# A change to a kernel

A Trainium2 kernel in Tile. Each change is traced through the code before it is run; then its result is given, and at the end why.

## The inputs

From the reference program:

~~~python
D_MODEL = 1024
BATCH = 1
SEQ = 1024
DEPTH = 1
N_META = 16
CHUNK = 64
PAD_FRONT = CHUNK - N_META
N_BRANCH = 3
BRANCH_WIDTH = D_MODEL
NORM_EPS = 1e-6
DT_MIN = 0.001
DT_MAX = 0.1
SSD_HEAD_DIM = 64
SSD_HEADS = BRANCH_WIDTH // SSD_HEAD_DIM
SSD_WIDTH = SSD_HEADS * SSD_HEAD_DIM
SSD_GROUPS = 2
SSD_STATE = 128
SSD_CONV = 4
SSD_XBC = SSD_WIDTH + 2 * SSD_GROUPS * SSD_STATE
SC_WIDTH = BRANCH_WIDTH
SC_CONV = 3
DN_HEAD_DIM = 128
DN_HEADS = BRANCH_WIDTH // DN_HEAD_DIM
DN_WIDTH = DN_HEADS * DN_HEAD_DIM
DN_CONV = 4
IN_SIZES = (
    SSD_WIDTH,
    SSD_XBC,
    SSD_HEADS,
    SC_WIDTH,
    SC_WIDTH,
    SC_WIDTH,
    SC_WIDTH,
    3 * DN_WIDTH,
    DN_WIDTH,
    DN_HEADS,
    DN_HEADS,
    N_BRANCH * D_MODEL,
)
IN_WIDTH = sum(IN_SIZES)
kernel_name = "hybrid_ssd_shortconv_gdn_block"
_first_inputs = setup_inputs
_narrow_inputs = setup_inputs
~~~

The reference program's inputs, by name, type and shape:

~~~text
x: float32 [1, 1024, 1024]
meta_tokens: float32 [16, 1024]
norm_pre: float32 [1, 1024]
norm_post: float32 [1, 1024]
w_in: float32 [1, 1024, 13856]
ssd_conv_w: float32 [1, 4, 1536]
ssd_conv_b: float32 [1, 1536]
ssd_dt_bias: float32 [1, 16]
ssd_a_log: float32 [1, 16]
ssd_d: float32 [1, 16]
ssd_norm: float32 [1, 1024]
sc_conv_w: float32 [1, 3, 1024]
dn_conv_w: float32 [1, 4, 3072]
dn_dt_bias: float32 [1, 8]
dn_a_log: float32 [1, 8]
dn_norm: float32 [1, 128]
w_branch: float32 [1, 3, 1024, 1024]
w_out: float32 [1, 1024, 1024]
~~~

## The kernel

This version passes the check below. Parts that the changes do not touch are left out, as marked.

~~~python
from contextlib import ExitStack
import concourse.bass as bass
import concourse.tile as tile
from concourse import mybir
from concourse.masks import make_identity
from concourse._compat import with_exitstack
F32 = mybir.dt.float32
F32R = mybir.dt.float32r
F16 = mybir.dt.float16
AF = mybir.ActivationFunctionType
ALU = mybir.AluOpType
PSUM = bass.MemoryType.PSUM
DRAM = bass.MemoryType.DRAM
P = 128
D = 1024
KT = D // P
SEQ = 1024
META = 16
TK = META + SEQ
HALO = 4
XO, XW = 48, 1088
HALF = 512
EPS = 1e-6
NCH = 1 + SEQ // P
C_SZ, C_SX, C_SB, C_SC, C_DT = 0, 1024, 2048, 2304, 2560
C_CB, C_CC, C_CH, C_CG = 2576, 3600, 4624, 5648
C_Q, C_K, C_V, C_DZ = 6672, 7696, 8720, 9744
C_DB, C_DA, C_G = 10768, 10776, 10784
SSD_H, DN_H = 16, 8
NDEC = SSD_H + DN_H
NSM = NDEC + DN_H
LEVELS = 7
PS_DENSE, PS_MIX = 3, 4
ORDER = (2, 1, 0)
HK = KT // 2
GAPS = {"sm": 1.0, 8: 2.3, 7: 2.0, 6: 1.75, 5: 1.45, "s0": 2.0, "sd": 2.4, "sx": 2.0, "sg": 2.0, "sl": 2.6}
class Block:
    def __init__(self, i, l, n, t0, c0):
        self.i, self.l, self.n, self.t0, self.c0 = i, l, n, t0, c0
        self.w = l * n
        self.toks = slice(t0, t0 + l * n)
        self.outs = slice(t0 - META, t0 - META + l * n)
        self.chunks = slice(c0, c0 + n)
        self.levels = l.bit_length() - 1
    def tok(self, j):
        return slice(self.t0 + j * self.l, self.t0 + (j + 1) * self.l)
    def out(self, j):
        return slice(self.t0 - META + j * self.l, self.t0 - META + (j + 1) * self.l)
    def col(self, j):
        return slice(j * self.l, (j + 1) * self.l)
    def split(self, ap):
        return ap.rearrange("p (c f) -> p c f", c=self.n)
# ... lines 53 to 55 left out
BLOCKS = (B0, B1, B2)
BIG = (B1, B2)
def three(t0):
    n = TK - t0
    b = n // 6 * 2
    return [(t0, n - 2 * b), (t0 + n - 2 * b, b), (t0 + n - b, b)]
TWO = [(META, HALF), (META + HALF, HALF)]
# ... lines 63 to 68 left out
):
    nc = tc.nc
    V, A, GP, PE, DMA = nc.vector, nc.scalar, nc.gpsimd, nc.tensor, nc.sync
    w_in, w_branch, w_out = w_in[0], w_branch[0], w_out[0]
    x, out = x[0], out[0]
    def hand_pool(name, bufs=1, **kw):
        st = ExitStack()
        return st.enter_context(tc.tile_pool(name=name, bufs=bufs, reuse_waits="tile", **kw)), st
    pers = ctx.enter_context(tc.tile_pool(name="pers", bufs=1))
# ... lines 78 to 81 left out
    dram = ctx.enter_context(tc.tile_pool(name="dram", bufs=1, space=DRAM))
    def mt(name):
        return psm.tile([P, 512], F32, tag="m", name=name)
    y_sd = [dram.tile([P, SEQ], F32, name=f"y_sd{i}") for i in range(KT)]
    cum_d = dram.tile([NDEC, TK], F32, name="cum_d")
    OPS = ("11", "n21", "t2", "t3", "t1", "t4", "22")
    opd = {s: {o: dram.tile([P, HK, HALF], F32, name=f"{s}_{o}") for o in OPS}
           for s in ("x", "dn", "sc", "sd", "wo")}
    conv = {(i, j): dram.tile([P, HK, HALF], F32, name=f"conv{i}{j}") for i in range(2) for j in range(2)}
    def quarters(s, i, j):
        return [opd[s][n] for n in {(0, 0): ("11",), (0, 1): ("t1", "t3"), (1, 0): ("n21",), (1, 1): ("22",)}[i, j]]
    def background(eng, *args, **kw):
        tc.keep_in_program_order(eng.dma_start(*args, **kw))
    def sums(s, straight=None):
        o = dict(opd[s], **(straight or {}))
        for dst, a, b in (("t1", None, "11"), ("t3", None, "22"), ("t2", "t1", "22"), ("t4", "t2", "n21")):
            if a:
                background(GP, o[dst], o[a])
                yield 0
            background(GP, o[dst], o[b], accum_op=ALU.add, max_dma_last_dim=2048)
            yield 0
    rin_d = [dram.tile([1, SEQ], F32, name=f"rin_d{g}") for g in range(2)]
    ident = pers.tile([P, P], F32, name="ident")
    make_identity(nc, ident)
    eps = pers.tile([P, 1], F32, name="eps")
    V.memset(eps, EPS)
    warm = pers.tile([P, 1], F32, name="warm")
    A.activation(warm, eps, AF.Sqrt)
    snw = pers.tile([P, KT], F32, name="snw")
    nsnw = pers.tile([P, KT], F32, name="nsnw")
    xh, xl = (xp.tile([P, KT, XW], F32R, name=n, align_bytes=256)[:, :, XO:XO + TK] for n in ("xh", "xl"))
    jobs, raws, splits = [], {}, {}
    def load_raw(i):
        if i < len(jobs) and i not in raws:
            raw = wp.tile([P, KT, P], F32, tag="wraw", name=f"raw{i}")
            DMA.dma_start(raw, jobs[i][0].rearrange("(k p) f -> p k f", p=P))
            raws[i] = raw
    def split(i):
        if i < len(jobs) and i not in splits:
            load_raw(i)
            w = wp.tile([P, 2, KT, P], F32R, tag="w", name=f"w{i}")
            wh, wl = w[:, 0], w[:, 1]
            A.copy(wh, raws[i])
            V.tensor_tensor(wl, raws[i], wh.bitcast(F32), ALU.subtract)
            splits[i] = (wh, wl)
    def run_jobs(i0, i1):
        for i in range(i0, i1):
            split(i)
            load_raw(i + 1)
            w = splits.pop(i)
            for n, cost in enumerate(jobs[i][1](w)):
                if n == 10:
                    split(i + 1)
                    load_raw(i + 2)
                yield cost
    def dense(w, rh, rl, groups, use, m=P, name="d"):
        wh, wl = w
        for gi, (c0, n) in enumerate(groups):
            ps = psd.tile([P, 512], F32, tag="d", name=f"{name}{gi}")
# ... lines 141 to 149 left out
            yield 3 * n
    def weave(mix, n_dense, gap):
        i0 = weave.done
        weave.done = i0 + n_dense
# ... lines 154 to 163 left out
        for _ in stream:
# ... lines 165 to 168 left out
    gain = pool.tile([P, D], F32, name="gain", tag="sca", bufs=1)
    ntile = (TK + P - 1) // P
    def norm_load(i):
        n = min(P, TK - i * P)
        xt = pool.tile([P, D], F32, name=f"xt{i}", tag="tm", bufs=3)
        if i == 0:
            DMA.dma_start(xt[META:], x[0:P - META, :])
            DMA.dma_start(xt[:META], meta)
            GP.dma_start(gain, norm_pre.broadcast_to([P, D]))
        else:
            DMA.dma_start(xt[:n], x[i * P - META:i * P - META + n, :])
        return xt, n
    def norm_tile(i, xt, n):
        sq = pool.tile([P, D], F32, name=f"sq{i}", tag="zT", bufs=2)
        rs = pool.tile([P, 1], F32, name=f"rs{i}", tag="rs", bufs=3)
# ... lines 184 to 199 left out
    identh = cst.tile([P, P], F16, name="identh")
    tri = cst.tile([P, P], F32, name="tri")
    masks = cst.tile([P, LEVELS, P], F16, name="masks")
    cols = cst.tile([P, 256], F32, name="cols")
    dcol = cst.tile([P, KT], F32, name="dcol")
    cmean = cst.tile([P, P], F32, name="cmean")
    cmeanr = cst.tile([P, P], F32R, name="cmeanr")
    eps2 = cst.tile([P, 1], F32, name="eps2")
    ndnw = cst.tile([P, 1], F32, name="ndnw")
    def constants():
# ... lines 210 to 213 left out
        GP.affine_select(out=tri, in_=tri, pattern=[[1, P]], compare_op=ALU.is_ge, fill=0.0, base=0,
                         channel_multiplier=-1)
        V.tensor_copy(identh, ident)
        for n in range(LEVELS):
            m = 1 << n
            nb = P // (2 * m)
            mk0 = pool.tile([P, P], F32, tag="R", name=f"mk{n}", bufs=2)
# ... lines 221 to 230 left out
        rows0 = pool.tile([P, P], F32, tag="vn", name="rows0", bufs=2)
        rows1 = pool.tile([P, P], F32, tag="vn", name="rows1", bufs=2)
# ... lines 233 to 250 left out
    def dn_cw(k, t):
        c = k * 24 + t
        return cols[:, c:c + 1]
    def sc_cw(k, t):
        c = 96 + k * 8 + t
        return cols[:, c:c + 1]
    def sd_cw(k, t):
        c = 128 + k * 12 + t
        return cols[:, c:c + 1]
    def sd_cb(t):
        return cols[:, 176 + t:177 + t]
    dnw = cols[:, 196:197]
    dt_tm = cst.tile([P, NCH, SSD_H], F32, name="dt_tm")
    beta = cst.tile([P, NCH, DN_H], F32, name="beta")
    nbeta = cst.tile([P, NCH, DN_H], F32, name="nbeta")
    ncum = cst.tile([P, NCH, NDEC], F32, name="ncum")
    necum = cst.tile([P, NCH, NDEC], F32, name="necum")
    edec = cst.tile([P, NCH, NDEC], F32, name="edec")
    etot = cst.tile([P, NCH, NDEC], F32, name="etot")
    sm_parts = {}
    def scalars_load():
        wraw = pool.tile([P, KT, NSM], F32, name="smw", tag="AH128", bufs=2)
        for c0, o0, n in ((C_DT, 0, SSD_H), (C_DA, SSD_H, DN_H), (C_DB, NDEC, DN_H)):
            DMA.dma_start(wraw[:, :, o0:o0 + n], w_in[:, c0:c0 + n].rearrange("(k p) f -> p k f", p=P))
        bias = pool.tile([P, NSM], F32, name="smbias", tag="S", bufs=2)
# ... lines 276 to 278 left out
        alog = pool.tile([P, NDEC], F32, name="alog", tag="S", bufs=2)
        DMA.dma_start(alog[:, 0:SSD_H], ssd_a_log.broadcast_to([P, SSD_H]))
        DMA.dma_start(alog[:, SSD_H:NDEC], dn_a_log.broadcast_to([P, DN_H]))
        swa = pool.tile([P, KT, 2, NSM], F32R, name="swa", tag="XU128", bufs=2)
        swb = pool.tile([P, KT, 2, NSM], F32R, name="swb", tag="XU128", bufs=2)
# ... lines 284 to 287 left out
        sp = pool.tile([2 * NSM, TK], F32, name="sproj", tag="vT", bufs=1)
        add2 = pool.tile([2 * NSM, NSM], F32, name="add2", tag="vn", bufs=2)
        V.tensor_tensor(add2, ident[:2 * NSM, 0:NSM], ident[:2 * NSM, NSM:2 * NSM], ALU.add)
        sm_parts.update(bias=bias, alog=alog, sp=sp, add2=add2)
        def products():
            for gi, (c0, n) in enumerate(three(0)):
                o = psd.tile([P, 512], F32, tag="d", name=f"sm{gi}")[:2 * NSM, :n]
                for k in range(KT):
                    PE.matmul(o, lhsT=swa[:, k].rearrange("p a f -> p (a f)"), rhs=xh[:, k, c0:c0 + n],
                              start=k == 0, stop=False)
                    PE.matmul(o, lhsT=swb[:, k].rearrange("p a f -> p (a f)"), rhs=xl[:, k, c0:c0 + n],
                              start=False, stop=k == KT - 1)
                    if k < KT - 1:
                        yield 2 * n
                A.copy(sp[:, c0:c0 + n], o)
                yield 2 * n
        return products()
    def scalars():
        bias, alog, sp, add2 = (sm_parts[n] for n in ("bias", "alog", "sp", "add2"))
        def t(name, tag, dt=F32):
            return pool.tile([P, NCH, NDEC], dt, name=name, tag=tag + "128", bufs=2)
        ps = mt("smt")
# ... lines 310 to 313 left out
        v = pool.tile([P, NCH, NSM], F32, name="smv", tag="F128", bufs=2)
# ... lines 315 to 322 left out
        ea = pool.tile([P, NDEC], F32, name="smea", tag="vn", bufs=2)
        A.activation(e, vd, AF.Abs)
        A.activation(e, e, AF.Exp, scale=-1.0)
# ... lines 326 to 365 left out
    def big(name, tag, bufs, n=TK):
        return pool.tile([P, n], F32, name=name, tag=tag, bufs=bufs)
    def tmp(name, n=TK + HALO):
        return pool.tile([P, n], F32, name=name, tag="t", bufs=5)
    def tmaj(name):
        return pool.tile([P, NCH, P], F32, name=name, tag="tm", bufs=3)
    def sq_mat(b, name, tag, bufs, dt=F32):
        return pool.tile([b.l, b.n, b.l], dt, name=f"{name}_{b.i}", tag=f"{tag}{b.l}", bufs=bufs)
    def conv_job(cw, dst, t0, name, bias=None):
        def go(w):
            raw = tmp(name + "raw")
# ... lines 377 to 391 left out
        return go
    def act_job(dst, name, fn=AF.Silu):
        def go(w):
            yield from dense(w, xh, xl, TWO,
                             lambda o, c0, n: A.activation(dst[:, c0 - META:c0 - META + n], o, fn), name=name)
        return go
    def lazy(col, fn):
        jobs.append((w_in[:, col:col + P], fn))
    def cum_row(hd, name):
        r = tmp(name)
        DMA.dma_start(r[:, :TK], cum_d[hd:hd + 1, :].broadcast_to([P, TK]))
        return r
    def decay(row, hd, b, name):
        f = sq_mat(b, name, "F", 2)
        V.tensor_tensor(f, b.split(row[:b.l, b.toks]), ncum[:b.l, b.chunks, hd:hd + 1].broadcast_to([b.l, b.n, b.l]),
                        ALU.add)
        GP.affine_select(out=f, in_=f, pattern=[[0, b.n], [1, b.l]], compare_op=ALU.is_ge, fill=-30000.0, base=0,
                         channel_multiplier=-1)
        A.activation(f, f, AF.Exp)
        return f
    def to_tm(src, b, name, t0=0):
        ps = mt(f"{name}{b.i}")
        for j in range(b.n):
            tk = b.tok(j)
            PE.transpose(ps[:b.l, j * P:(j + 1) * P], src[:, tk.start - t0:tk.stop - t0], ident)
        return ps[:b.l, :b.n * P].rearrange("p (c f) -> p c f", f=P)
    def dn_jobs(h, tiles):
        n = f"dn{h}"
        def k(w):
            kq = tiles["kq"] = pool.tile([P, 2, TK], F32, name=n + "kq", tag="kq", bufs=2)
            tiles["k"], tiles["q"] = kq[:, 0, :], kq[:, 1, META:]
            yield from conv_job(lambda i: dn_cw(i, 8 + h), tiles["k"], 0, n + "k")(w)
        def q(w):
            yield from conv_job(lambda i: dn_cw(i, h), tiles["q"], META, n + "q")(w)
        def z(w):
            tiles["z"] = big(n + "z", "zT", 2, SEQ)
            yield from act_job(tiles["z"], n + "z")(w)
        def v(w):
            tiles["v"] = big(n + "v", "vT", 1)
            yield from conv_job(lambda i: dn_cw(i, 16 + h), tiles["v"], 0, n + "v")(w)
        lazy(C_K + h * P, k)
        lazy(C_Q + h * P, q)
        lazy(C_DZ + h * P, z)
        lazy(C_V + h * P, v)
    def dn_mix(h, tiles):
        qT, kT, vT, zT = (tiles[c] for c in "qkvz")
# ... lines 438 to 443 left out
        rn = pool.tile([P, NCH], F32, name=n + "rn", tag="rn", bufs=2)
# ... lines 445 to 453 left out
        A.activation(rn, rn, AF.Sqrt, bias=eps)
# ... lines 455 to 471 left out
        PT, Y, AH, AL, XU = {}, {}, {}, {}, {}
        def idb(b):
            return identh[:b.l, None, :b.l].broadcast_to([b.l, b.n, b.l])
        for b in BLOCKS:
# ... lines 476 to 499 left out
            XU[b] = pool.tile([b.l, 2 * b.w + b.l], F16, name=f"{n}XU{b.i}", tag=f"XU{b.l}", bufs=2)
            yield 1500
        def U(b):
            return b.split(XU[b][:, 0:b.w])
        def X(b):
            return b.split(XU[b][:, b.w:2 * b.w])
        def parity(ap, m, odd):
            return ap.rearrange("p (q h i) -> p q h i", h=2, i=m)[:, :, odd, :]
        def both(b, m):
            pair = XU[b][:, 0:2 * (b.w + m)].rearrange("p (u r) -> p u r", u=2)[:, :, 0:b.w]
            return pair.rearrange("p u (q h i) -> p u q h i", h=2, i=m)[:, :, :, 0, :]
        def masked(b, lv):
            c = sq_mat(b, f"{n}C{lv}", "C", 4, F16)
            V.tensor_tensor(c, AH[b], masks[:b.l, lv:lv + 1, :b.l].broadcast_to([b.l, b.n, b.l]), ALU.mult)
            return c
        C = {b: masked(b, 0) for b in BLOCKS}
# ... lines 516 to 523 left out
        for lv in range(1, LEVELS):
            m = 1 << lv
            todo = [b for b in BLOCKS if lv < b.levels]
            Z = {}
            bank = None
            for b in todo:
# ... lines 530 to 533 left out
                for j in range(b.n):
                    PE.matmul(pz[:, j * b.l // 2:(j + 1) * b.l // 2], lhsT=C[b][:, j, :],
                              rhs=parity(U(b)[:, j, :], m, 0), start=True, stop=True)
                z = Z[b] = sq_mat(b, f"{n}Z{lv}", "Z", 2, F16)
                zf = z.rearrange("p c l -> p (c l)")
                GP.memset(parity(zf, m, 1), 0.0)
                A.copy(parity(zf, m, 0), pz.rearrange("p (q i) -> p q i", i=m))
                if lv + 1 < b.levels:
                    C[b] = masked(b, lv + 1)
            yield 2000
            for b in todo:
                hw = b.w // 2
                pux = mt(f"{n}u{lv}_{b.i}")
                for u in range(2):
                    for j in range(b.n):
                        o = pux[:b.l, u * hw + j * b.l // 2:u * hw + (j + 1) * b.l // 2]
                        lhs, rhs = (X(b), Z[b]) if u == 0 else (Z[b], X(b))
                        PE.matmul(o, lhsT=lhs[:, j, :], rhs=parity(rhs[:, j, :], m, u), start=True, stop=True)
                xu = both(b, m)
                V.tensor_tensor(xu, pux[:b.l, :b.w].rearrange("p (u q i) -> p u q i", u=2, i=m), xu, ALU.add)
            yield 2200
        E = {}
        for b in BLOCKS:
            pr = mt(f"{n}e{b.i}")
            for j in range(b.n):
                PE.matmul(pr[:b.l, b.col(j)], lhsT=AH[b][:, j, :], rhs=U(b)[:, j, :], start=True, stop=False)
                PE.matmul(pr[:b.l, b.col(j)], lhsT=AL[b][:, j, :], rhs=U(b)[:, j, :], start=False, stop=True)
            iu = sq_mat(b, n + "iu", "C", 4, F16)
            V.tensor_tensor(iu, idb(b), U(b), ALU.subtract)
            E[b] = sq_mat(b, n + "E", "Z", 2, F16)
            V.tensor_tensor(E[b], b.split(pr[:b.l, :b.w]), iu, ALU.add)
        yield 2000
        for b in BLOCKS:
            py = mt(f"{n}y{b.i}")
            for j in range(b.n):
                PE.matmul(py[:b.l, b.col(j)], lhsT=E[b][:, j, :], rhs=X(b)[:, j, :], start=True, stop=True)
            Y[b] = sq_mat(b, n + "Y", "Y", 2)
            V.tensor_tensor(Y[b], b.split(py[:b.l, :b.w]), X(b), ALU.add)
        yield 2000
        A.activation(ec, ec, AF.Exp)
        V.tensor_tensor(ec, qT[:, :SEQ], ec, ALU.mult)
        A.activation(qT[:, :SEQ], qT[:, :SEQ], AF.Square, scale=P * EPS ** 0.5)
        S = None
        tail = []
        for b in BLOCKS:
            po = None if b is B0 else psm.tile([P, 512], F32, tag="o", name=f"{n}o{b.i}", bufs=1)
            for j in range(b.n):
                c = b.c0 + j
                if S is None:
                    R = vtm[:b.l, c, :]
                else:
                    pks = mt(f"{n}ks{c}")
                    PE.matmul(pks[:b.l, :P], lhsT=kT[:, b.tok(j)], rhs=S, start=True, stop=True)
                    R = pool.tile([P, P], F32, name=f"{n}R{c}", tag="R", bufs=2)
                    V.scalar_tensor_tensor(R, pks[:, :P], necum[:, c, hd:hd + 1], vtm[:, c, :], ALU.mult, ALU.add)
                    yield 1000
                pvn = mt(f"{n}pn{c}")
                PE.matmul(pvn[:b.l, :P], lhsT=Y[b][:, j, :], rhs=R, start=True, stop=True)
                vn = pool.tile([P, P], F32, name=f"{n}vn{c}", tag="vn", bufs=2)
                A.mul(vn[:b.l], pvn[:b.l, :P], beta[:b.l, c, h:h + 1])
                yield 1000
                Sn = None
                if c < NCH - 1:
                    psu = mt(f"{n}su{c}")
                    PE.matmul(psu[:, :P], lhsT=kd[:b.l, c, :], rhs=vn[:b.l], start=True, stop=True)
                    Sn = pool.tile([P, P], F32, name=f"{n}S{c}", tag="S", bufs=2)
                    if S is None:
# ... lines 601 to 603 left out
                if b is not B0:
                    oo = po[:, j * P:(j + 1) * P]
                    PE.matmul(oo, lhsT=S, rhs=ec[:, b.out(j)], start=True, stop=False)
                    PE.matmul(oo, lhsT=vn, rhs=PT[b][:, j, :], start=False, stop=True)
                S = Sn
                yield 1000
            if b is B0:
                continue
            osq = pool.tile([P, HALF], F32, name=f"{n}osq{b.i}", tag="An128", bufs=2)
            A.activation(osq, po, AF.Square)
            GP.tensor_tensor(osq, osq, qT[:, b.outs], ALU.add)
            oh = pool.tile([P, HALF], F32R, name=f"{n}oh{b.i}", tag="PT128", bufs=2)
            A.copy(oh, osq)
            ol = pool.tile([P, HALF], F32R, name=f"{n}ol{b.i}", tag="ol", bufs=2)
            GP.tensor_tensor(ol, osq, oh.bitcast(F32), ALU.subtract)
            V.scalar_tensor_tensor(zT[:, b.outs], po, dnw if h // HK == b.i - 1 else ndnw, zT[:, b.outs],
                                   ALU.mult, ALU.mult)
            tail.append((b, osq, oh, ol))
        yield 4500
        for b, osq, oh, ol in tail:
            pm = mt(f"{n}ms{b.i}")
            PE.matmul(pm, lhsT=cmeanr, rhs=oh, start=True, stop=False)
            PE.matmul(pm, lhsT=cmeanr, rhs=ol, start=False, stop=True)
            A.activation(osq, pm, AF.Sqrt, bias=eps2)
            V.reciprocal(osq, osq)
            V.tensor_tensor(zT[:, b.outs], zT[:, b.outs], osq, ALU.mult)
            yield 1500
        for j in range(2):
            for dst in quarters("dn", h // HK, j):
                DMA.dma_start(dst[:, h % HK, :], zT[:, j * HALF:(j + 1) * HALF])
    def sc_jobs(t):
        n = f"sc{t}"
        tl = {}
        h0 = META - 2
        def c(w):
            tl["c"] = tmp(n + "c")
            yield from dense(w, xh, xl, three(h0), lambda o, c0, m: A.copy(tl["c"][:, c0:c0 + m], o), name=n + "c")
        def hh(w):
            ch = tl["c"]
            yield from dense(w, xh, xl, three(h0),
                             lambda o, c0, m: V.tensor_tensor(ch[:, c0:c0 + m], o, ch[:, c0:c0 + m], ALU.mult),
                             name=n + "h")
            acc = tl["a"] = big(n + "a", "sca", 1, SEQ)
            V.tensor_scalar(acc, ch[:, h0:h0 + SEQ], sc_cw(0, t), None, ALU.mult)
            for k in range(1, 3):
                V.scalar_tensor_tensor(acc, ch[:, h0 + k:h0 + k + SEQ], sc_cw(k, t), acc, ALU.mult, ALU.add)
        def g(w):
            gs = tmp(n + "g")
            yield from act_job(gs, n + "g")(w)
            V.tensor_tensor(tl["a"], tl["a"], gs[:, :SEQ], ALU.mult)
            for j in range(2):
                (GP if t == KT - 1 else DMA).dma_start(conv[t // HK, j][:, t % HK, :], tl["a"][:, j * HALF:(j + 1) * HALF])
        return (C_CC + t * P, c), (C_CH + t * P, hh), (C_CG + t * P, g)
    pairs = {}
    def pair(i):
        if i not in pairs:
            pairs[i] = pool.tile([P, 2, TK], F32, name=f"pair{i}", tag="kq", bufs=2)
        return pairs[i]
    def sdg_jobs(g, grp):
        n = f"sg{g}"
        def bj(w):
            grp["B"] = big(n + "B", "vT", 1)
            yield from conv_job(lambda i: sd_cw(i, 8 + g), grp["B"], 0, n + "B", sd_cb(8 + g))(w)
        def cj(w):
            grp["C"] = pair(g)[:, 0, :]
            yield from conv_job(lambda i: sd_cw(i, 10 + g), grp["C"], META, n + "C", sd_cb(10 + g))(w)
        lazy(C_SB + g * P, bj)
        lazy(C_SC + g * P, cj)
    def sd_jobs(t, tiles):
        n = f"sd{t}"
        def xj(w):
            tiles["x"] = pair(t % 2)[:, 1, :]
            yield from conv_job(lambda i: sd_cw(i, t), tiles["x"], 0, n + "x", sd_cb(t))(w)
        def zj(w):
            tiles["z"] = big(n + "z", "zT", 2, SEQ)
            tiles["r"] = [cum_row(2 * t + a, f"{n}r{a}") for a in range(2)]
            yield from act_job(tiles["z"], n + "z")(w)
        lazy(C_SX + t * P, xj)
        lazy(C_SZ + t * P, zj)
    def sdg_mix(g, grp):
        n = f"sg{g}"
        BT, CT = grp["B"], grp["C"]
        Btm = grp["Btm"] = tmaj(n + "Btm")
        cb = grp["cb"] = {}
        for b in BLOCKS:
            pb = to_tm(BT, b, n + "pb")
            A.copy(Btm[:b.l, b.chunks, :], pb)
            yield 1000
            if b is B0:
                continue
            pc = mt(f"{n}cb{b.i}")
            for j in range(b.n):
                PE.matmul(pc[:, b.col(j)], lhsT=BT[:, b.tok(j)], rhs=CT[:, b.out(j)], start=True, stop=True)
            cb[b] = sq_mat(b, n + "cb", "An", 2)
            A.copy(cb[b], b.split(pc))
            yield 750
    def sd_mix(t, grp, tiles):
# ... lines 701 to 704 left out
        if t % 4 == 0:
            grp["sqa"] = {b: pool.tile([P, b.w], F32, name=f"sqa{t}_{b.i}", tag="Y128", bufs=2) for b in BIG}
        sqa = grp["sqa"]
        rows = tiles["r"]
        ec = rows[0][:, META:TK]
        xd, xw = tmaj(n + "xd"), tmaj(n + "xw")
        def per_head(src, b):
            return src[:b.l, b.chunks, h0:h0 + 2].unsqueeze(3).broadcast_to([b.l, b.n, 2, 64])
        def heads(ap):
            return ap.rearrange("p c (a b) -> p c a b", a=2)
        H = {b: pool.tile([P, b.n, P], F32, name=f"{n}H{b.i}", tag="XU128", bufs=2) for b in BIG}
        for b in BLOCKS:
# ... lines 717 to 720 left out
            yield 800 if b is B0 else 1600
            psu = mt(f"{n}su{b.i}")
            for j in range(b.n):
                c = b.c0 + j
                if c == NCH - 1:
                    continue
                PE.matmul(psu[:, j * P:(j + 1) * P], lhsT=Btm[:b.l, c, :], rhs=xw[:b.l, c, :], start=True, stop=True)
            for j in range(b.n):
                c = b.c0 + j
                if c == NCH - 1:
                    continue
# ... lines 732 to 734 left out
                else:
                    for a in range(2):
                        sl = slice(a * 64, (a + 1) * 64)
                        V.scalar_tensor_tensor(Hn[:, sl], H[b][:, j, sl], etot[:, c, h0 + a:h0 + a + 1],
                                               psu[:, j * P + a * 64:j * P + (a + 1) * 64], ALU.mult, ALU.add)
            if b is not B0:
                G = []
                for a in range(2):
                    f = decay(rows[a], h0 + a, b, f"{n}F{a}")
                    A.activation(ec[a * 64:(a + 1) * 64, b.outs], rows[a][a * 64:(a + 1) * 64, b.toks], AF.Exp)
                    V.tensor_tensor(f, f, cb[b], ALU.mult)
                    G.append(f)
                    yield 2600
                po = psm.tile([P, 512], F32, tag="o", name=f"{n}o{b.i}", bufs=1)
                for j in range(b.n):
                    PE.matmul(po[:, b.col(j)], lhsT=H[b][:, j, :], rhs=CT[:, b.out(j)], start=True, stop=True)
            if b is B0:
                continue
            pdg = mt(f"{n}dg{b.i}")
            for j in range(b.n):
                for a in range(2):
                    sl = slice(a * 64, (a + 1) * 64)
                    PE.matmul(pdg[sl, b.col(j)], lhsT=xd[:, b.c0 + j, sl], rhs=G[a][:, j, :], start=True, stop=True)
            V.tensor_tensor(ec[:, b.outs], po, ec[:, b.outs], ALU.mult)
            V.scalar_tensor_tensor(xT[:, b.toks], xT[:, b.toks], dcol[:, t:t + 1], pdg, ALU.mult, ALU.add)
            V.tensor_tensor(xT[:, b.toks], xT[:, b.toks], ec[:, b.outs], ALU.add)
            V.tensor_tensor(zT[:, b.outs], xT[:, b.toks], zT[:, b.outs], ALU.mult)
            yield 600
        A.dma_start(y_sd[t], zT)
        for b in BIG:
            if t % 4 == 0:
                A.activation(sqa[b], zT[:, b.outs], AF.Square)
            else:
                sq = pool.tile([P, b.w], F32, name=f"{n}sq{b.i}", tag="PT128", bufs=2)
                A.activation(sq, zT[:, b.outs], AF.Square)
                V.tensor_tensor(sqa[b], sqa[b], sq, ALU.add)
        if t % 4 == 3:
            yield 3000
            for b in BIG:
                ps = mt(f"{n}ms{b.i}")
                sh = pool.tile([P, b.w], F32R, name=f"{n}sh{b.i}", tag="PT128", bufs=2)
                A.copy(sh, sqa[b])
                sl = pool.tile([P, b.w], F32R, name=f"{n}sl{b.i}", tag="ol", bufs=2)
                V.tensor_tensor(sl, sqa[b], sh.bitcast(F32), ALU.subtract)
                PE.matmul(ps, lhsT=cmeanr, rhs=sh, start=True, stop=False)
                PE.matmul(ps, lhsT=cmeanr, rhs=sl, start=False, stop=True)
                A.activation(sqa[b], ps, AF.Sqrt, bias=eps, scale=P / 512)
                V.reciprocal(sqa[b][0:1, :], sqa[b][0:1, :])
                A.dma_start(rin_d[t // 4][:, b.outs], sqa[b][0:1, :])
    def right_x():
        for i in range(2):
            for j in range(2):
                ts = slice(META + j * HALF, META + (j + 1) * HALF)
                for u in range(2):
                    ks = slice(i * HK + 2 * u, i * HK + 2 * u + 2)
                    t = tmp(f"xr{i}{j}{u}")[:, :SEQ].rearrange("p (k t) -> p k t", k=2)
                    h, l = xh[:, ks, ts].bitcast(F32), xl[:, ks, ts].bitcast(F32)
                    if i == j:
                        V.tensor_tensor(t, h, l, ALU.add)
                    else:
                        V.scalar_tensor_tensor(t, h, -1.0, l, ALU.mult, ALU.subtract)
                    for dst in quarters("x", i, j):
                        background(A, dst[:, 2 * u:2 * u + 2, :], t)
                    yield 0
    def turns(*gens):
        gens = list(gens)
        while gens:
            for g in list(gens):
                if next(g, None) is None:
                    gens.remove(g)
                else:
                    yield 0
    wo_straight = {n: w_out[i * HALF:(i + 1) * HALF, i * HALF:(i + 1) * HALF].rearrange("(k p) f -> p k f", p=P)
                   for i, n in enumerate(("11", "22"))}
    def right_wo():
        for i in range(2):
            for u in range(2):
                rows = w_out[(i * HK + 2 * u) * P:(i * HK + 2 * u + 2) * P, (1 - i) * HALF:(2 - i) * HALF]
                t = tmp(f"won{i}{u}")[:, :SEQ].rearrange("p (k t) -> p k t", k=2)
                background(DMA, t, rows.rearrange("(k p) f -> p k f", p=P))
                yield 0
                A.mul(t, t, -1.0)
                for dst in quarters("wo", i, 1 - i):
                    background(A, dst[:, 2 * u:2 * u + 2, :], t)
                yield 0
    dnt = [{} for _ in range(DN_H)]
    sdt = [{} for _ in range(KT)]
    grps = [{}, {}]
    plan = []
    def slot(kind, mix, *fns):
        n0 = len(jobs)
        for f in fns:
            f()
        plan.append((kind, mix, len(jobs) - n0))
    def chain(*gens):
        for g in gens:
            yield from g()
    sc = iter([f for t in range(KT) for f in sc_jobs(t)])
    def sc_next(n):
        for _ in range(n):
            lazy(*next(sc))
    def beside(main, side, every):
        for n, want in enumerate(main()):
            yield want
            if n % every == every - 1:
                next(side, None)
    pause = lambda n: (0 for _ in range(n))
    early = (lambda: (yield from chain(right_x, lambda: turns(sums("x"), right_wo()),
                                       lambda: turns(sums("wo", wo_straight), pause(6)))))()
    late = sums("dn")
    slot("dn", None, lambda: dn_jobs(0, dnt[0]))
    for h, n in enumerate((3, 3, 2, 3, 2, 3, 2, 3)):
        fs = [lambda h=h: dn_jobs(h + 1, dnt[h + 1])] if h < DN_H - 1 else [
            lambda: sdg_jobs(0, grps[0]), lambda: sd_jobs(0, sdt[0])]
        slot(4 + n, lambda h=h: beside(lambda: dn_mix(h, dnt[h]), early, 9), *fs, lambda n=n: sc_next(n))
    for t in range(KT):
        g = t // 4
        gens = ([lambda g=g: sdg_mix(g, grps[g])] if t % 4 == 0 else []) + [
            lambda t=t, g=g: sd_mix(t, grps[g], sdt[t])]
        mix = lambda gens=gens: beside(lambda: chain(*gens), late, 9)
        fs = []
        if t == 3:
            fs.append(lambda: sdg_jobs(1, grps[1]))
        fs.append((lambda t=t: sd_jobs(t + 1, sdt[t + 1])) if t < KT - 1 else lambda: sc_next(3))
        kind = {0: "s0", 3: "sx", 4: "sg", KT - 1: "sl"}.get(t, "sd")
        slot(kind, mix, *fs)
    tiles0 = [norm_load(i) for i in range(3)]
    smd = scalars_load()
    load_raw(0)
    first = run_jobs(0, 1)
    def take(gen, n):
        for _ in range(n):
            next(gen, None)
# ... lines 868 to 876 left out
    for _ in first:
        pass
    weave.done = 1
    plan[0] = ("sm", scalars(), plan[0][2] - 1)
    for kind, mix, n in plan:
        weave(mix() if callable(mix) else mix, n, GAPS[kind])
    wk_st.close()
    cst_st.close()
# ... lines 885 to 887 left out
    c1 = ctx.enter_context(tc.tile_pool(name="c1", bufs=1, reuse_waits="tile"))
    psc = ctx.enter_context(tc.tile_pool(name="psc", bufs=2, space=PSUM, reuse_waits="tile"))
    c2 = []
    PAIRS = 4
    SUB, ADD = ALU.subtract, ALU.add
    def block(tag):
        return c1.tile([P, HK, HALF], F32, name=tag + "_", tag=tag)
    spare = {}
    def ring(tag, shape, dt, bufs=4):
        spare[tag] = [c1.tile(list(shape), dt, name=f"{tag}_{n}", tag=tag, bufs=bufs) for n in range(bufs)]
    def take_tile(tag, shape, dt, name, bufs=4):
        return spare[tag].pop(0) if spare.get(tag) else c1.tile(list(shape), dt, name=name, tag=tag, bufs=bufs)
    def bank(tag):
        return psc.tile([P, 2, HALF], F32, tag=tag, name="p" + tag)
    def cols_of(src, c0=0):
        def load(t, i, j):
            DMA.dma_start(t, src[i * HALF:(i + 1) * HALF, c0 + j * HALF:c0 + (j + 1) * HALF].rearrange(
                "(k p) f -> p k f", p=P))
        return load
    groups = []
    merged, gate = {}, {}
    class Group:
        def __init__(self, kind, b):
            self.n, self.kind, self.b = len(groups), kind, b
            self.blk, self.raw, self.t, self.w, self.ps, self.st = {}, {}, {}, {}, {}, {}
            self.wsrc = {"g": cols_of(w_in, C_G + b * D), "b": cols_of(w_branch[b]), "cg": cols_of(w_in, C_CG),
                         "cb": cols_of(w_in, C_CB)}.get(kind)
            self.ops = opd[("sd", "sc", "dn")[b] if kind == "b" else "x"]
            if kind == "o":
                self.ops = dict(opd["wo"], **wo_straight)
        def load(self, *tags):
            for tag in tags:
                i, j = int(tag[1]) - 1, int(tag[2]) - 1
                if self.kind == "o":
                    self.blk[tag] = merged[j, i]
                else:
                    if self.n or tag not in self.blk:
                        self.blk[tag] = block(tag)
                    self.wsrc(self.blk[tag], j, i)
    POST = ("cb",)
# ... lines 928 to 935 left out
    def wk(t, u):
        return t[:, :, u * 256:(u + 1) * 256]
    NEG = (1, 4, 5)
    BANK = "yzyyzyz"
    LEFT = ("a11", "a12", "s2", "a21", "a11", "a22", "a12")
    def from_stream(g, ph):
        return g.n == 0 and ph < 2
    def t_load(g, ph):
        if from_stream(g, ph):
            return
        for u in range(2):
            t = g.raw[ph, u] = take_tile("tr", (P, 2, HALF), F32, f"tr{g.n}_{ph}{u}")
            DMA.dma_start(t, g.ops[OPS[ph]][:, 2 * u:2 * u + 2, :])
    def t_prep(g, ph, u):
        if from_stream(g, ph):
            ks, ts = slice(ph * HK + 2 * u, ph * HK + 2 * u + 2), slice(META, META + HALF)
            g.t[ph, u] = xh[:, ks, ts], xl[:, ks, ts]
            return
        h = take_tile("th", (P, 2, HALF), F32R, f"th{g.n}_{ph}{u}")
        l = c1.tile([P, 2, HALF], F32R, name=f"tl{g.n}_{ph}{u}", tag="tl", bufs=4)
        src = g.raw.pop((ph, u))
        A.copy(h, src)
        V.tensor_tensor(l, src, h.bitcast(F32), SUB)
        g.t[ph, u] = h, l
    def w_prep(g, ph, u):
        k = g.blk
        if ph == 2:
            if u == 0 and g.n:
                k["s2"] = block("s2")
            V.tensor_tensor(wk(k["s2"], u), wk(k["a22"], u), wk(k["a21"], u), SUB)
        src = wk(k[LEFT[ph]], u)
        w = c1.tile([P, 2, HK, 256], F32R, name=f"w{g.n}_{ph}{u}", tag="w", bufs=3)
        if ph in NEG and not from_stream(g, ph):
            A.mul(w[:, 0], src, -1.0)
            V.scalar_tensor_tensor(w[:, 1], src, -1.0, w[:, 0].bitcast(F32), ALU.mult, SUB)
        else:
            A.copy(w[:, 0], src)
            V.tensor_tensor(w[:, 1], src, w[:, 0].bitcast(F32), SUB)
        g.w[ph, u] = w
    def left_sum(g, dst, x, y, op):
        k = g.blk
        for u in range(2):
            V.tensor_tensor(wk(k[dst], u), wk(k[x], u), wk(k[y], u), op)
    def product(g, ph, q):
        u = q // 2
        fresh = ph in (0, 4) or (g.n, ph) == (0, 1)
        if fresh and q % 2 == 0:
            g.ps[BANK[ph], u] = bank(BANK[ph])
        o = g.ps[BANK[ph], u][:, q % 2, :]
        w = g.w[ph, u]
        cs = slice((q % 2) * P, (q % 2 + 1) * P)
        for k in range(HK):
            th, tl = g.t[ph, k // 2]
            r1, r2 = th[:, k % 2, :], tl[:, k % 2, :]
            PE.matmul(o, lhsT=w[:, 0, k, cs], rhs=r1, start=fresh and k == 0, stop=False, skip_group_check=not fresh)
            PE.matmul(o, lhsT=w[:, 0, k, cs], rhs=r2, start=False, stop=False, skip_group_check=not fresh)
            PE.matmul(o, lhsT=w[:, 1, k, cs], rhs=r1, start=False, stop=k == HK - 1, skip_group_check=not fresh)
    def passing(g, ph, u):
        if ph == 0 and g.n:
            g.ps["z", u] = bank("z")
            A.copy(g.ps["z", u], g.ps["y", u])
        elif ph in (0, 2, 3):
            t = g.st[ph, u] = c1.tile([P, 2, HALF], F32, tag=f"u{ph or 3}", name=f"u{ph}_{g.n}{u}", bufs=2)
            A.copy(t, g.ps["y", u])
    def quarter_tile(store, name, i, j):
        if (i, j) not in store:
            store[i, j] = c2[0].tile([P, HK, HALF], F32, name=f"{name}{i}{j}", tag=f"{name}{i}{j}")
        return store[i, j]
    def finish(g, i, j, u):
        t = g.ps["y" if (i, j) == (1, 0) else "z", u]
        part = {(0, 0): None if g.n else 0, (1, 1): 3, (0, 1): 2}.get((i, j))
        if part is not None:
            k = g.st.pop((part, u))
            V.tensor_tensor(k, t, k, ADD)
            t = k
        qs = slice(2 * u, 2 * u + 2)
        if g.kind == "g":
            if u == 0:
# ... lines 1014 to 1019 left out
        elif g.kind == "cb":
            cv = gate[i, j][:, qs, :]
            V.scalar_tensor_tensor(cv, t, 1.0 if i == j else -1.0, cv, ALU.mult, ALU.mult)
            for dst in quarters("sc", i, j):
                GP.dma_start(dst[:, qs, :], cv)
        elif g.kind == "b":
            gt, m = gate[i, j][:, qs, :], quarter_tile(merged, "mg", i, j)[:, qs, :]
# ... lines 1027 to 1038 left out
    def out_setup():
        fin["gpost"] = c1.tile([P, D], F32, name="gpost", tag="gpost", bufs=2)
        DMA.dma_start(fin["gpost"], norm_post.broadcast_to([P, D]))
        fin["ss"] = c1.tile([P, SEQ // P, 4], F32, name="oss", tag="oss")
        fin["junk"] = c1.tile([P, HALF], F32, name="ojunk", tag="rin")
    def residual(tag, t0):
        xr = block(tag).rearrange("p k f -> p (k f)")
        for v in range(2):
            t = t0 + v
            fin["x", t] = xr[:, v * D:(v + 1) * D]
            DMA.dma_start(fin["x", t], x[t * P:(t + 1) * P, :])
    def out_piece(i, j, q, src, dst):
        t = i * PAIRS + q
        ss = fin["ss"][:, t, :]
        A.activation(fin["junk"], src, AF.Square, accum_out=ss[:, j:j + 1])
        V.tensor_tensor(dst, src, fin["gpost"][:, j * HALF:(j + 1) * HALF], ALU.mult)
        fin["o", t, j] = dst
        if ("o", t, 1 - j) not in fin:
            return
        tot = ss[:, 2:3]
        V.tensor_tensor(tot, ss[:, 0:1], ss[:, 1:2], ADD)
        A.activation(tot, tot, AF.Sqrt, bias=eps, scale=1.0 / D)
        V.reciprocal(tot, tot)
        for jj in (1 - j, j):
            es = slice(jj * HALF, (jj + 1) * HALF)
            o = fin["o", t, jj]
            V.scalar_tensor_tensor(o, o, tot, fin["x", t][:, es], ALU.mult, ADD)
            (DMA if jj else A).dma_start(out[t * P:(t + 1) * P, es], o)
    def scale_tasks():
        todo = []
        def close():
            i, j, u, t, r = todo.pop(0)
            n = i * HK + 2 * u
            for k in range(2):
                w = (snw if i == j else nsnw)[:, n + k:n + k + 1]
                V.scalar_tensor_tensor(t[:, k, :], t[:, k, :], w, r, ALU.mult, ALU.mult)
            for dst in quarters("sd", i, j):
                background(GP, dst[:, 2 * u:2 * u + 2, :], t)
        for i in range(2):
            for j in range(2):
                js = slice(j * HALF, (j + 1) * HALF)
                for u in range(2):
                    if todo:
                        close()
                    if u == 0:
                        r = take_tile("rin", (P, HALF), F32, f"rin{i}{j}", 1)
                        DMA.dma_start(r, rin_d[i][:, js].broadcast_to([P, HALF]))
                    t = c1.tile([P, 2, HALF], F32, name=f"ys{i}{j}{u}", tag="gpost", bufs=2)
                    for k in range(2):
                        background(GP, t[:, k, :], y_sd[i * HK + 2 * u + k][:, js])
                    todo.append((i, j, u, t, r))
                    yield 0
                    yield 0
        close()
    scale, sd_sums, sc_sums = scale_tasks(), sums("sd"), sums("sc")
    tick = c1.tile([P, 1], F32, name="tick", tag="tick")
    sc0 = 7 * (2 + len(POST))
    def extra(n, q):
        if q == 2 and 8 <= n < 25:
            next(scale, None)
        side = sc_sums if n in range(sc0 + 1, sc0 + 7) else sd_sums if n in range(sc0 + 8, sc0 + 20, 2) else None
        if q == 3 and side is not None:
            h = groups[n // 7].t[n % 7, 0][0]
            tc.keep_in_program_order(GP.tensor_copy(tick, h[:, 0, 0:1].bitcast(F32)))
            next(side, None)
    PARKED = {0: (0, 0), 3: (1, 1), 4: (1, 0), 5: (0, 1)}
    g0 = groups[0]
    with tc.high_priority(offset=400):
        g0.load("a11")
    for tag in ("a22", "a12", "a21"):
        g0.blk[tag] = block(tag)
    ring("tr", (P, 2, HALF), F32)
    ring("rin", (P, HALF), F32, 1)
    g0.blk["s2"] = block("s2")
    ring("th", (P, 2, HALF), F32R)
    with tc.high_priority(offset=400):
        for u in range(2):
            t_prep(g0, 0, u)
            w_prep(g0, 0, u)
    g0.load("a12", "a22", "a21")
    steps = [(g, ph) for g in groups for ph in range(7)]
    for n, (g, ph) in enumerate(steps):
        nxt = groups[g.n + 1] if g.n < last else None
        prev = groups[g.n - 1] if g.n else None
        if n + 2 < len(steps):
            t_load(*steps[n + 2])
        if nxt is not None:
            nxt.load(*{3: ("a21",), 4: ("a11",), 5: ("a22",), 6: ("a12",)}.get(ph, ()))
        if (g.n, ph) == (0, 2):
            xp_st.close()
            c2.append(ctx.enter_context(tc.tile_pool(name="c2", bufs=1, side="right", reuse_waits="tile")))
        if g.kind == POST[0] and ph in PARKED:
            ij = PARKED[ph]
            gate.pop(ij, None)
# ... lines 1133 to 1141 left out
        for q in range(PAIRS):
# ... lines 1143 to 1148 left out
            if q == 1:
                if ph == 3:
                    left_sum(g, "a11", "a11", "s2", ADD)
                elif ph == 4:
                    left_sum(g, "a12", "a12", "s2", SUB)
                elif ph == 6 and nxt is not None and nxt.kind != "o":
                    left_sum(nxt, "a21", "a11", "a21", SUB)
            if q % 2:
                if ph == 0 and prev is not None:
                    finish(prev, 0, 1, u)
                elif ph == 2:
# ... lines 1160 to 1170 left out
_INS = ["x", "meta_tokens", "norm_pre", "norm_post", "w_in", "ssd_conv_w", "ssd_conv_b", "ssd_dt_bias", "ssd_a_log",
        "ssd_d", "ssd_norm", "sc_conv_w", "dn_conv_w", "dn_dt_bias", "dn_a_log", "dn_norm", "w_branch", "w_out"]
_OUTS = [((1, 1024, 1024), "float32")]
def kernel(**inputs):
# ... lines 1175 to 1178 left out
    from concourse.bass_utils import run_bass_kernel_spmd as _run
    nc = _bacc.Bacc("TRN2", target_bir_lowering=False, num_devices=1)
    arrays, args = {}, []
    for name in _INS:
        a = _np.ascontiguousarray(inputs[name])
        arrays[f"in_{name}_dram"] = a
        args.append(nc.dram_tensor(f"in_{name}_dram", a.shape, _mybir.dt.from_np(a.dtype), kind="ExternalInput").ap())
    for i, (shape, dtype) in enumerate(_OUTS):
        dt = _mybir.dt.from_np(_np.dtype(dtype))
        args.append(nc.dram_tensor(f"out_{i}_dram", shape, dt, kind="ExternalOutput").ap())
    with _tile.TileContext(nc) as tc:
        hybrid_block(tc, *args)
    r = _run(nc, [arrays], core_ids=[0])
# ... lines 1192 to 1194 left out
~~~

## The check

Each version is built for the chip and then run in the instruction-level simulator with its race detector on. The run must end, and the outputs must be finite and agree with the reference within bounds. A version can fail by a data race, a semaphore race, a deadlock, NaN or inf, wrong values, a read of memory that it has not written, or a refusal by the build. The simulator fills memory that was never written with NaN and refuses most reads of bytes that still belong to an earlier tile. Tile gives a tile its slot at its first write; tiles of one tag take their slots in the order in which the code first writes them, while other ready work may be reordered; a deadlock over slots is found when the kernel is built. The race detector takes semaphore waits and drains, with what follows from them, as order. Queue order serves between TensorE's matmuls and transposes, except in the row-tile case below; on another engine it does not order a compute instruction's write after an earlier compute instruction's read, whatever the distance. It also counts as data races, when nothing orders them, two engines on one PSUM bank and 32-partition quadrant, reads included; two matmuls from different row tiles of one tiling mode into one bank and quadrant; and two Pool instructions in which different Q7 cores both read or both write the same 16 partitions, the cores being counted from each operand's start partition. A wait on an engine's compute instruction covers its earlier compute instructions. Most reads of SBUF or PSUM bytes last written under another tensor's name are refused, padding included.

## Change 1, to the kernel above

~~~diff
--- before.py
+++ after.py
@@ -770,17 +770,16 @@
                 V.tensor_tensor(sqa[b], sqa[b], sq, ALU.add)
         if t % 4 == 3:
             yield 3000
+            ps = mt(f"{n}ms")
             for b in BIG:
-                ps = mt(f"{n}ms{b.i}")
-                sh = pool.tile([P, b.w], F32R, name=f"{n}sh{b.i}", tag="PT128", bufs=2)
-                A.copy(sh, sqa[b])
-                sl = pool.tile([P, b.w], F32R, name=f"{n}sl{b.i}", tag="ol", bufs=2)
-                V.tensor_tensor(sl, sqa[b], sh.bitcast(F32), ALU.subtract)
-                PE.matmul(ps, lhsT=cmeanr, rhs=sh, start=True, stop=False)
-                PE.matmul(ps, lhsT=cmeanr, rhs=sl, start=False, stop=True)
-                A.activation(sqa[b], ps, AF.Sqrt, bias=eps, scale=P / 512)
-                V.reciprocal(sqa[b][0:1, :], sqa[b][0:1, :])
-                A.dma_start(rin_d[t // 4][:, b.outs], sqa[b][0:1, :])
+                for j in range(b.n):
+                    c = b.c0 - 1 + j
+                    PE.matmul(ps[:, 2 * c:2 * c + 2], lhsT=sqa[b][:, b.col(j)], rhs=cmean[:, 0:2], start=True, stop=True)
+            r = pool.tile([P, SEQ // P], F32, name=f"{n}r", tag="rn", bufs=2)
+            A.activation(r, ps[:, :2 * SEQ // P].rearrange("p (c a) -> p c a", a=2)[:, :, 0], AF.Sqrt, bias=eps, scale=P / 512)
+            V.reciprocal(r, r)
+            with nc.allow_non_contiguous_dma(reason="a factor a token"):
+                A.dma_start(rin_d[t // 4].rearrange("o (c p) -> p (o c)", p=P), r)
     def right_x():
         for i in range(2):
             for j in range(2):
@@ -817,6 +816,23 @@
                 for dst in quarters("wo", i, 1 - i):
                     background(A, dst[:, 2 * u:2 * u + 2, :], t)
                 yield 0
+    def scale_first():
+        for j in range(2):
+            js = slice(j * HALF, (j + 1) * HALF)
+            r = pool.tile([P, HALF], F32, name=f"rin0{j}", tag="vT", bufs=1)
+            background(GP, r, rin_d[0][:, js].broadcast_to([P, HALF]))
+            for u in range(2):
+                t = tmp(f"ys0{j}{u}")[:, :SEQ].rearrange("p (k t) -> p k t", k=2)
+                for k in range(2):
+                    background(GP, t[:, k, :], y_sd[2 * u + k][:, js])
+                yield 0
+                yield 0
+                for k in range(2):
+                    w = (snw if j == 0 else nsnw)[:, 2 * u + k:2 * u + k + 1]
+                    V.scalar_tensor_tensor(t[:, k, :], t[:, k, :], w, r, ALU.mult, ALU.mult)
+                for dst in quarters("sd", 0, j):
+                    background(GP, dst[:, 2 * u:2 * u + 2, :], t)
+                yield 0
     dnt = [{} for _ in range(DN_H)]
     sdt = [{} for _ in range(KT)]
     grps = [{}, {}]
@@ -841,7 +857,7 @@
     pause = lambda n: (0 for _ in range(n))
     early = (lambda: (yield from chain(right_x, lambda: turns(sums("x"), right_wo()),
                                        lambda: turns(sums("wo", wo_straight), pause(6)))))()
-    late = sums("dn")
+    late, later = sums("dn"), scale_first()
     slot("dn", None, lambda: dn_jobs(0, dnt[0]))
     for h, n in enumerate((3, 3, 2, 3, 2, 3, 2, 3)):
         fs = [lambda h=h: dn_jobs(h + 1, dnt[h + 1])] if h < DN_H - 1 else [
@@ -851,7 +867,7 @@
         g = t // 4
         gens = ([lambda g=g: sdg_mix(g, grps[g])] if t % 4 == 0 else []) + [
             lambda t=t, g=g: sd_mix(t, grps[g], sdt[t])]
-        mix = lambda gens=gens: beside(lambda: chain(*gens), late, 9)
+        mix = lambda gens=gens, t=t: beside(lambda: chain(*gens), late if t < 5 else later, 6 if t < 5 else 3)
         fs = []
         if t == 3:
             fs.append(lambda: sdg_jobs(1, grps[1]))
@@ -951,7 +967,7 @@
             ks, ts = slice(ph * HK + 2 * u, ph * HK + 2 * u + 2), slice(META, META + HALF)
             g.t[ph, u] = xh[:, ks, ts], xl[:, ks, ts]
             return
-        h = take_tile("th", (P, 2, HALF), F32R, f"th{g.n}_{ph}{u}")
+        h = c1.tile([P, 2, HALF], F32R, name=f"th{g.n}_{ph}{u}", tag="th", bufs=4)
         l = c1.tile([P, 2, HALF], F32R, name=f"tl{g.n}_{ph}{u}", tag="tl", bufs=4)
         src = g.raw.pop((ph, u))
         A.copy(h, src)
@@ -964,7 +980,7 @@
                 k["s2"] = block("s2")
             V.tensor_tensor(wk(k["s2"], u), wk(k["a22"], u), wk(k["a21"], u), SUB)
         src = wk(k[LEFT[ph]], u)
-        w = c1.tile([P, 2, HK, 256], F32R, name=f"w{g.n}_{ph}{u}", tag="w", bufs=3)
+        w = take_tile("w", (P, 2, HK, 256), F32R, f"w{g.n}_{ph}{u}", 3)
         if ph in NEG and not from_stream(g, ph):
             A.mul(w[:, 0], src, -1.0)
             V.scalar_tensor_tensor(w[:, 1], src, -1.0, w[:, 0].bitcast(F32), ALU.mult, SUB)
@@ -1074,7 +1090,7 @@
                 V.scalar_tensor_tensor(t[:, k, :], t[:, k, :], w, r, ALU.mult, ALU.mult)
             for dst in quarters("sd", i, j):
                 background(GP, dst[:, 2 * u:2 * u + 2, :], t)
-        for i in range(2):
+        for i in (1,):
             for j in range(2):
                 js = slice(j * HALF, (j + 1) * HALF)
                 for u in range(2):
@@ -1094,7 +1110,7 @@
     tick = c1.tile([P, 1], F32, name="tick", tag="tick")
     sc0 = 7 * (2 + len(POST))
     def extra(n, q):
-        if q == 2 and 8 <= n < 25:
+        if q == 2 and 9 <= n < 18:
             next(scale, None)
         side = sc_sums if n in range(sc0 + 1, sc0 + 7) else sd_sums if n in range(sc0 + 8, sc0 + 20, 2) else None
         if q == 3 and side is not None:
@@ -1109,8 +1125,8 @@
         g0.blk[tag] = block(tag)
     ring("tr", (P, 2, HALF), F32)
     ring("rin", (P, HALF), F32, 1)
+    ring("w", (P, 2, HK, 256), F32R, 3)
     g0.blk["s2"] = block("s2")
-    ring("th", (P, 2, HALF), F32R)
     with tc.high_priority(offset=400):
         for u in range(2):
             t_prep(g0, 0, u)
~~~

### Trace

1. The diff in order, facts only.
   - `sd_mix`, t % 4 == 3: one PSUM tile `ps` (tag m) replaces two. Eight fp32 matmuls write 2 columns each. `r` [128, 8] (tag rn, bufs 2) goes by one strided DMA to `rin_d[t // 4]`. The tiles `sh` and `sl` are gone.
   - New `scale_first`: tag vT (bufs 1), tag t (bufs 5), reads of `rin_d[0]` and `y_sd[0..3]`, writes to `quarters("sd", 0, j)`.
   - `late, later`: two side generators.
   - `beside`: `late` every 6 for t < 5, `later` every 3 for t = 5, 6, 7.
   - `t_prep`: `th` by `c1.tile`, bufs 4. `w_prep`: `w` by `take_tile`, bufs 3.
   - `scale_tasks`: i only 1. `extra`: n in 9..17.
   - `ring("w", ...)` added, `ring("th", ...)` removed.

2. Statistic, indices. `c = b.c0 - 1 + j`: B1 has c0 = 1 and n = 4, giving c = 0..3; B2 has c0 = 5, giving c = 4..7. Columns `2*c:2*c+2` run 0:2, 2:4, ..., 14:16. The read takes `ps[:, :16]` as (8, 2), element 0, so all its columns are written. Each matmul has start=True on disjoint columns. By the Trainium skill's page on PSUM, `first_mm` clears bits and not data, and no group here adds a second matmul, so nothing is lost.

3. Is the value the same? `lhsT=sqa[b][:, b.col(j)]` is [128 channels, 128 tokens] and `rhs=cmean[:, 0:2]` is [128, 2], so the output is a per-token mean of the four-tile sum. Scale P/512 turns it into a mean over 512. `cmean` is filled in `constants`, whose lines are partly left out; `cmeanr` served the same mean before. Both operands are fp32 in SBUF, the output is fp32 in one bank, and ScalarE and VectorE may work on `r`. This agrees.

4. The DMA. `rin_d[g]` is [1, 1024]; "o (c p) -> p (o c)" with p = 128 is [128, 8] with token c*128 + p, matching `r[p, c]`. o has size 1, so (o c) merges. Runs are 4 bytes, 1024 descriptors, far under 65,535 per engine, and the non-contiguous context covers them. Closed.

5. Tag rn: [P, 8] fits the [P, 9] slot, and the last DN reader comes long before t = 3. The removed `sh` and `sl` only release slots in PT128 and ol.

6. `scale_first` sources. First call is in slot t = 5. `y_sd[0..3]` were written at t = 0..3 and `rin_d[0]` at the end of t = 3, earlier in the code, under the same names. Weights: j = 0 takes `snw`, j = 1 `nsnw`, columns 2u + k, as the old i = 0 branch did. Closed.

7. Could tag vT deadlock? grp[1]["B"] takes it in slot t = 3 and its readers are in `sdg_mix(1)` at t = 4. `rin00` comes at t = 5, `rin01` after the last multiply with `rin00`. No later waiter is its own supplier.

8. Could tag t, bufs 5, deadlock? In slot t: rows of t (2), then either the conv raw (1) or rows of t+1 (2), plus one `ys0` tile. That is at most 2 + 2 + 1 = 5. The preceding `ys0` tile has all its readers already in the code. In slot 7: rows 2, `c` 1, `ys0` 1, then `gs` 1, 5 at most. It fits as far as the printed lines show; `weave` is partly left out.

9. Does `late` finish? `sums` yields 6 times (1 + 1 + 2 + 2). `sdg_mix` yields 1 + 2 + 2 = 5. `sd_mix` yields 3 (800/1600), 4 (2600) and 2 (600), 9 in all, 10 where t % 4 == 3. Every 6: t = 0 has 14 yields, n = 5, 11, 2 calls; t = 1: 1; t = 2: 1; t = 3: 1; t = 4: 2. Seven calls against 6 operations, so all DN sums are issued.

10. Does `later` finish? Per (j, u) it has `yield 0`, `yield 0`, then the multiplies, the stores and a third `yield 0`. Four pairs need 12 calls, with the last stores executed within call 12. `beside` with every = 3 calls at n = 2, 5, 8. t = 5: 9 yields, 3 calls. t = 6: 3 calls. t = 7: 10 yields, n = 0..9, n = 9 gives 9 % 3 = 0, so 3 calls. The sum is 9.

11. By hand: calls 1-3 serve (0, 0), calls 4-6 (0, 1), calls 7-9 (1, 0). Pair j = 1, u = 1 never starts. Is it drained somewhere? After the plan loop come `wk_st.close()` and `cst_st.close()`. The unprinted lines around there are unchanged by the diff, so they cannot name `later`, which the diff introduces. The yields of `sd_mix` that are printed number 9; its few unprinted lines are not counted on for more.

12. Does another writer fill the gap? `quarters("sd", 0, 1)` is `t1` and `t3`; pair (1, 1) would write `dst[:, 2:4, :]`, 2 of 4 k-slices. `scale_tasks` now has `for i in (1,)`, which writes `n21` and `22` only. So `opd["sd"]["t1"][:, 2:4]` and `t3[:, 2:4]` have no writer of the plain copy kind. `sums("sd")` then does `background(GP, o["t1"], o["11"], accum_op=ALU.add)`, which reads and adds onto those bytes, and `t2` is copied from `t1`.

13. What arrives there? Never-written DRAM bytes are NaN in the simulator; NaN plus `11` stays NaN. `t_load` takes the operands into the "b" group for SSD, whose products feed `merged` and the output. Tile finds a writer for both tensors (the u = 0 halves), so the build has no reason here to object.

14. Remaining places. `scale_tasks` with i = 1: 4 pairs, 8 yields, and a ninth call runs the last `close()`; n in 9..17 is 9 calls, so it finishes, with its sources (`y_sd[4..7]`, `rin_d[1]`) written by t = 7. `ring("w")` names 3 tiles, popped in order, then `c1.tile` under the same tag and bufs 3; slots come at first write, in the same order. `th` keeps tag and bufs 4. No size changes.

15. Weighing. The statistic, tags and rings hold. The side generator is called 9 times for 12 needed, on every schedule, leaving half of two SSD operand tensors unwritten. The forecast is that NaN from that DRAM enters through the accumulating sums and is met as non-finite data. A report phrased as an unwritten read is the next candidate.

Verdict before the run: it produces NaN or inf (chance of passing: 7 in 100).

### Result

The version produced NaN or inf.

~~~text
NonfiniteError: sd_t1_106 has 131072 nan elements, 50%
~~~

## Trying a fix

Steps 10 to 13 found it: `sd_t1_106` holds 128 x 4 x 512 elements, and its 131072 NaN are the two k-slices that pair j = 1, u = 1 never stores. This repair supplies calls 10 to 12 before `wk_st.close()` through a smaller `every`.

~~~diff
--- before.py
+++ after.py
@@ -868,5 +868,5 @@
         gens = ([lambda g=g: sdg_mix(g, grps[g])] if t % 4 == 0 else []) + [
             lambda t=t, g=g: sd_mix(t, grps[g], sdt[t])]
-        mix = lambda gens=gens, t=t: beside(lambda: chain(*gens), late if t < 5 else later, 6 if t < 5 else 3)
+        mix = lambda gens=gens, t=t: beside(lambda: chain(*gens), late if t < 5 else later, 6 if t < 5 else 2)
         fs = []
         if t == 3:
~~~

With 9, 9 and 10 yields, every second one gives 4, 4 and 5 calls: 13 for 12, the last stores at n = 7 of t = 7. The second and third `ys0` tiles now live across slot boundaries, but only one lives at a time, so tag t still needs at most 2 + 2 + 1 = 5. A left-out line of `conv_job` or `weave`, or a later fault that the NaN hid, remains the risk; it looks small. Chance of passing: 86 in 100.

The patched version passed the check.

The pass shows that the twelve needed resumes came and that tag t met no deadlock over its five slots on the build; the count of thirteen comes from the printed yields; the patched version was not run on a chip. The patch cures the fault by writing the missing bytes. It gives up only the spacing of three yields between resumes. The new statistic and the rings passed together, not proven alone. Draining `later` before `wk_st.close()` would also supply the missing calls.

## Why change 1 failed

The deciding rule comes from the code: a generator runs only as far as it is resumed, and `beside` neither restarts nor drains its side generator. The NaN fill comes from the check. Before the change, `scale_tasks` looped `for i in range(2)` and wrote these slices itself. A chip would be harmed as well (not run): two of the four k-slices of `t1` and `t3` lack the scaled operand, and whatever DRAM held there is used.

The trace in hindsight. The forecast was right, by the real cause. Steps 10 to 12 decided it, and they hold.

The result fits step 11's count, which left the unprinted yields of `sd_mix` in doubt: half of `t1` is stored only if at least nine and fewer than twelve calls came. It also settles step 15's doubt between NaN and an unwritten-read report. Step 3 rested on left-out lines of `constants`, and step 8 on the partly unprinted `weave` and `conv_job`; the patched version keeps the new statistic and the tags, so no fault showed there. Step 13's path to the output was not shown, since the message stops at `sd_t1`.

To carry over. When work moves into a side generator that only another generator's yields advance, count the resumes it needs, up to its last store, against those it gets, and look for a final drain.
